# A change to a kernel

A Trainium2 kernel in raw Bass. Each change is traced through the code before it is run; then its result is given, and at the end why.

## The inputs

From the reference program:

~~~python
D_MODEL = 1024
BATCH = 1
SEQ = 256
DEPTH = 1
CONV_DIM = 512
CONV_WIDTH = 31
GLA_HEADS = 4
GLA_DK = 128
GLA_DV = 256
GLA_LOWRANK = 16
GLA_TAU = 16.0
GLA_CHUNK = 64
QK_DIM = GLA_HEADS * GLA_DK
V_DIM = GLA_HEADS * GLA_DV
N_BRANCH = 2
N_GROUPS = 4
EXPERTS_PER_GROUP = 8
N_EXPERTS = N_GROUPS * EXPERTS_PER_GROUP
TOP_K = 2
D_EXPERT = 512
EPS = 1e-6
N_MOD = 6
IN_SIZES = (2 * CONV_DIM, QK_DIM, QK_DIM, V_DIM, V_DIM, GLA_LOWRANK, N_BRANCH * D_MODEL)
IN_DIM = 2 * CONV_DIM + 2 * QK_DIM + 2 * V_DIM + GLA_LOWRANK + N_BRANCH * D_MODEL
DEPTH_2 = 2
D_MIX = D_MODEL
HEAD_DIM = 64
RWKV_WIDTH = D_MIX // 2
RWKV_HEADS = RWKV_WIDTH // HEAD_DIM
MOBA_WIDTH = D_MIX - RWKV_WIDTH
MOBA_HEADS = MOBA_WIDTH // HEAD_DIM
DECAY_LORA = 64
ICLR_LORA = 64
GATE_LORA = 128
RWKV_PROJ = 3 * RWKV_WIDTH + DECAY_LORA + ICLR_LORA + GATE_LORA
MOBA_PROJ = 3 * MOBA_WIDTH
D_PROJ = RWKV_PROJ + MOBA_PROJ
LNX_EPS = 64e-5
MOBA_BLOCK = 256
MOBA_TOPK = 3
MOBA_Q_CHUNK = 16
MEM_LEN = 256
def setup_inputs(seed=0):
    out = dict(first_inputs(seed))
    for name, value in second_inputs(seed + 1).items():
        if name != "x":
            out[name + "_2"] = value
    return out
def setup_inputs(seed=0):
    import zlib
    import numpy as np
    out = dict(_drawn_inputs(seed))
    spreads = {}
    factors = {'g_norm1': 3.083,
     'b_dw': 6.805,
     'g_conv_ln': 5.958,
     'b_conv_ln': 8.0,
     'b_conv_pw': 8.0,
     'b_a2': 8.0,
     'g_gla_norm': 5.902,
     'b_router_g': 8.0,
     'b_router_e': 8.0,
     'final_norm_g_2': 2.861,
     'ffn1_norm_g_2': 4.603,
     'mix_norm_g_2': 3.033,
     'rwkv_a0_2': 3.18,
     'rwkv_k_k_2': 4.798,
     'rwkv_k_a_2': 3.936,
     'rwkv_ln_g_2': 5.639,
     'rwkv_ln_b_2': 6.058,
     'xattn_norm_g_2': 8.0,
     'mem_norm_g_2': 8.0,
     'ffn2_norm_g_2': 5.871}
    for name, (base, spread) in spreads.items():
        noise = np.random.default_rng([zlib.crc32(name.encode()), seed]).standard_normal(out[name].shape)
        drawn = base * np.exp(spread * noise) if base else spread * noise
        out[name] = jnp.asarray(drawn.astype(out[name].dtype))
    for name, factor in factors.items():
        out[name] = (out[name] * factor).astype(out[name].dtype)
    return out
~~~

## The kernel

This version passes the check below. Parts that the changes do not touch are left out, as marked.

~~~python
import concourse.bass as bass
from concourse import mybir
import itertools
from contextlib import ExitStack
import numpy as np
F32 = mybir.dt.float32
ALU = mybir.AluOpType
ACT = mybir.ActivationFunctionType
AX = mybir.AxisListType
P = 128
SEQ = 256
D = 1024
KD = D // P
# ... lines 14 to 19 left out
GH, GDK, GDV, LOWRANK, TAU = 4, 128, 256, 16, 16.0
NG, EPG, NE, DE = 4, 8, 32, 512
DEPTH_2 = 2
W = 512
HD = 64
NH = 8
RB = 32
XH, XHD = 4, 256
# ... lines 28 to 31 left out
EYE = 0
ONES = 1
LEV = 2
UPPER = 9
UPPER_EQ = 10
# ... lines 37 to 41 left out
C_LEV = 1
# ... lines 43 to 70 left out
NDIST = 3 * P
# ... lines 72 to 111 left out
def build(nc, a, out):
    ctx = ExitStack()
    with ctx:
# ... lines 115 to 118 left out
        bank = [ctx.enter_context(nc.psum_tensor(f"bank{n}", [P, 512], F32)) for n in range(8)]
        x = sb("x", [NT, D])
        xT = sb("xT", [KD, SEQ])
        xs = sb("xs", [NT, D])
        ring = sb("ring", [SLOTS, SLOT])
        K = sb("K", [NCONST, P])
# ... lines 125 to 129 left out
        eye = K[:, EYE, :]
# ... lines 131 to 152 left out
        def flat(t):
            return t.rearrange("p a b -> p (a b)")
# ... lines 155 to 242 left out
        def gained_by_act(act, e, gain):
            for k in (0, 1, 4, 5):
                act.wait_ge(tr_full, 4 * e + (k // 2 + 1))
                nc.scalar.activation(xT[:, k, :], tr_bank(k), ACT.Copy, scale=gain[:, k:k + 1]).then_inc(xT_act, 1)
            act.wait_ge(x_ready, e - 1)
            row_sums()
        def gained_by_dve(dve, e, gain):
            for k in (2, 3, 6, 7):
                dve.wait_ge(tr_full, 4 * e + (k // 2 + 1))
                nc.vector.tensor_scalar(xT[:, k, :], tr_bank(k), gain[:, k:k + 1], None, ALU.mult).then_inc(xT_dve, 1)
# ... lines 253 to 270 left out
        AT = sb("AT", [3, GH * P], mix)
# ... lines 272 to 421 left out
        qm = sb("qm", [4, SEQ], moba)
        km = sb("km", [4, SEQ], moba)
        vm = sb("vm", [NT, W], moba)
        sm = sb("sm", [2, 384], moba)
        pmT = sb("pmT", [2, 384], moba)
# ... lines 427 to 433 left out
        mats = ExitStack()
# ... lines 435 to 442 left out
        X = pT[:, 8:12, :].rearrange("p (c a) t -> p c (a t)", c=2)
# ... lines 444 to 463 left out
        bias_dram = nc.dram_tensor("bias_by_distance", (NH, P, NDIST), F32)
# ... lines 465 to 486 left out
        at_s = sem("at_s")
        mb_sb = sem("mb_sb")
        at_max = sem("at_max")
        at_e = sem("at_e")
        at_p = sem("at_p")
        at_t = sem("at_t")
        at_tc = sem("at_tc")
        at_o = sem("at_o")
# ... lines 495 to 545 left out
        def sync1(sp):
# ... lines 547 to 553 left out
            def read(key):
# ... lines 555 to 559 left out
                elif kind == "in":
                    sp.wait_ge(proj_full, {4: 13, 5: 15}.get(n, 2 * n + 2 if n < 4 else G_R + 2 * (n - 6) + 2))
# ... lines 562 to 579 left out
            def expert_piece(e2, p):
                m, half, e = p // 4, (p // 2) % 2, p % 2
                if m < 2:
                    src = a[("w1", "w3")[m]][0, e2 + e].rearrange("(p k) n -> p k n", p=P)
                    sp.dma_start(up_rows(p), src[:, 4 * half:4 * half + 4, :]).then_inc(moe_full[p // 2], 16)
                else:
                    src = a["w2"][0, e2 + e].rearrange("(p k) n -> p k n", p=P)
                    sp.dma_start(down_rows(p), src[:, 2 * half:2 * half + 2, :]).then_inc(moe_full[p // 2], 16)
# ... lines 588 to 651 left out
        def tensor1(pe):
# ... lines 653 to 669 left out
            def ada_mm(i):
                pe.wait_ge(ada_acc, i - 3)
                pe.wait_ge(ada_taken, i - 3)
                if 6 <= i < 10:
                    hs = slice((i % 2) * 64, (i % 2) * 64 + 64)
# ... lines 675 to 752 left out
            for g in range(G_N):
                project(g)
                for kind, n in after[g]:
# ... lines 756 to 759 left out
                    else:
# ... lines 761 to 764 left out
                        for k in range(4):
                            src = cz[:, k, :] if n == 0 else zpad[:, k, 0:SEQ]
# ... lines 767 to 783 left out
            for g in range(4):
                t, hp = g // 2, g % 2
                for c in range(2):
# ... lines 787 to 789 left out
                    hs = slice(h * P, (h + 1) * P)
# ... lines 791 to 840 left out
        def scalar1(act):
# ... lines 842 to 846 left out
            for i in range(4):
# ... lines 848 to 850 left out
                nc.scalar.activation(acc[:, i % 2, :], bank[6 + i % 2][:, :], ACT.Copy).then_inc(ada_copied, 1)
# ... lines 852 to 864 left out
            nc.scalar.activation(a1T[0:LOWRANK, :], b[0:LOWRANK, 0:SEQ], ACT.Copy).then_inc(proj_act, 1)
# ... lines 866 to 879 left out
            for g in range(G_V, G_N):
                b = full(g)
                if g < G_R:
                    half = (g - G_V) // 2
                    nc.scalar.activation(v[:, (g - G_V) % 2, half * 512:(half + 1) * 512], b[:, :],
                                         ACT.Copy).then_inc(proj_act, 1)
                else:
                    m = 2 * (g - G_R)
                    dst, kind = (srT[:, m:m + 2, :], ACT.Silu) if g < G_GATES else (
                        sgT[:, m - 2 * KD // 2:m + 2 - 2 * KD // 2, :], ACT.Sigmoid)
                    nc.scalar.activation(flat(dst), b[:, :], kind).then_inc(proj_act, 1)
# ... lines 891 to 919 left out
            for t, done in enumerate((xs_act, xs_dve)):
                nc.scalar.activation(mem[:, t, :], mem[:, t, :], ACT.Copy, scale=rstd[:, t:t + 1]).then_inc(done, 1)
            act.wait_ge(bd_psum, 1)
            nc.scalar.activation(bydist[0:NH, 0:SEQ], bank[4][0:NH, 0:SEQ], ACT.Copy).then_inc(bd_ready, 1)
# ... lines 924 to 940 left out
        def vector1(dve):
# ... lines 942 to 957 left out
            def ada_take(i):
# ... lines 959 to 962 left out
                elif 6 <= i < 10:
                    hs = slice((i % 2) * 64, (i % 2) * 64 + 64)
                    nc.vector.tensor_copy(mcol[hs, (i - 2) // 2, :], bank[5][hs, 0:KD]).then_inc(ada_taken, 1)
# ... lines 966 to 989 left out
            def convolve(n):
                for tap in itertools.islice(taps, n):
                    for k in range(4):
                        src = zpad[:, k, tap:tap + SEQ]
# ... lines 994 to 1082 left out
            def accumulate(l):
# ... lines 1084 to 1090 left out
                for ch in range(2):
                    ps = bank[6 + ch][:, :].rearrange("p (h t) -> p h t", h=GH)
                    dst = AT[:, ch, :].rearrange("p (h t) -> p h t", h=GH)
# ... lines 1094 to 1117 left out
            def merge(g, bias):
# ... lines 1119 to 1127 left out
                else:
# ... lines 1129 to 1131 left out
                    dst = flat(sgT[:, m:m + 2, :])
                    nc.vector.tensor_tensor(dst, dst, t, ALU.add).then_inc(merged, 1)
# ... lines 1134 to 1165 left out
        def tensor_moe(pe):
            w = slot_w(wait_piece(pe, J1["kv", 0]), KD, 512)
            pe.wait_ge(xT_act, 2)
            def values(t, ks):
                for k in ks:
                    last = nc.tensor.matmul(bank[4 + 2 * t][:, :], gm_first[k][:, t * P:(t + 1) * P], w[:, k, :],
                                            start=(k == 0), stop=(k == KD - 1))
                if ks[-1] == KD - 1:
                    last.then_inc(kv_psum, 1)
# ... lines 1175 to 1316 left out
        def scalar_moe(act):
            def take_values(t):
                act.wait_ge(kv_psum, t + 1)
                nc.scalar.activation(v_out[:, t, 0:512], bank[4 + 2 * t][:, :], ACT.Copy).then_inc(kv_act, 1)
# ... lines 1321 to 1345 left out
        def scalar_gathered(act):
# ... lines 1347 to 1353 left out
            nc.scalar.activation(ye[:, 0, :], y[:, 0, 0:512], ACT.Copy).then_inc(ye_act, 1)
            nc.scalar.activation(whotT[:, 1, :], y[:, 0, 0:NT * P], ACT.Copy).then_inc(whotT_ready, 1)
            gathered(0)
            with act.Fori(0, PAIRS // 2) as i:
                for q in range(2):
# ... lines 1359 to 1363 left out
                    nc.scalar.activation(hTg[:, :], bank[2][:, :], ACT.Copy).then_inc(hT_ready, 1)
                    act.wait_ge(whotT_psum, n + 1)
                    nc.scalar.activation(whotT[:, q, :], bank[3][:, 0:NT * P], ACT.Copy).then_inc(whotT_ready, 1)
                    act.wait_ge(hid_down, n * 2 + 2)
                    nc.scalar.activation(ye[:, 0, :], bank[0][:, :], ACT.Copy).then_inc(ye_act, 1)
# ... lines 1369 to 1587 left out
        N_AT = NH + XH
# ... lines 1589 to 1642 left out
        def sync2(sp):
            def load(s, src, k, n):
                sp.dma_start(slot_w(s, k, n), src).then_inc(w_full[s], 16)
            def ffn(l, n):
# ... lines 1647 to 1649 left out
                for q in range(FB + N_DOWN):
# ... lines 1651 to 1656 left out
                    if q < FB:
                        dst = slot_w(s, KD, 512)
                        sp.dma_start(dst[:, :, 0:256], up[:, :, q * 256:(q + 1) * 256]).then_inc(w_full[s], 16)
# ... lines 1660 to 1713 left out
        def pool2(pool):
            norm_rstd(pool, N_FINAL)
            pool.wait_ge(x_ready, 3)
            src = bass.AP(bias_dram, P - 1, [[NDIST - 1, P], [P * NDIST, NH], [1, SEQ]])
            pool.dma_start(biasT[:, :, :], src).then_inc(bias_loaded, 16)
# ... lines 1719 to 1755 left out
        def tensor2(pe):
            def ffn(l, n):
# ... lines 1758 to 1769 left out
                def turned(g):
                    pe.wait_ge(hid_h, per_piece(f, 1, g, 1))
                    if g:
                        pe.wait_ge(ffn_copied, copied(f, "h", g - 1))
                    for c in range(2):
                        for t in range(NT):
                            last = nc.tensor.transpose(bank[3][:, c * SEQ + t * P:c * SEQ + (t + 1) * P],
                                                       hh[:, t, c * P:(c + 1) * P], eye)
                    last.then_inc(ffn_prod, 1)
                def up(g):
# ... lines 1780 to 1794 left out
                    product("P1", lambda k: xT[:, k, first], lambda k: w[:, k, gate]).then_inc(ffn_prod, 1)
                    pe.wait_ge(hid_g, sums(f, "up_weights", g))
                    product("P2", lambda k: xT[:, 4 + k, first], lambda k: w[:, 4 + k, gate]).then_inc(ffn_prod, 1)
# ... lines 1798 to 1802 left out
                    product("P4", lambda k: xT[:, 4 + k, second], T(4)).then_inc(hid_up, 1)
# ... lines 1804 to 1847 left out
            def project(l, m):
# ... lines 1849 to 1853 left out
                if m < 11:
                    s = wait_piece2(pe, J_MIX + m // 2, l)
                    w = slot_w(s, KD, 512)
                    for c in range(2):
                        col = (m % 2) * 256 + c * P
                        for k in range(KD):
                            if (m, c) == (0, 0):
                                chunk_ready(pe, l, 1, k)
                            last = nc.tensor.matmul(b[:, c * SEQ:(c + 1) * SEQ], w[:, k, col:col + P], xT[:, k, :],
                                                    start=(k == 0), stop=(k == KD - 1))
                else:
                    t = m - 11
                    for part in range(2):
                        s = wait_piece2(pe, J_MIX + 5 + part, l)
                        w = slot_w(s, KD, 512)[:, :, 256:512] if part == 0 else slot_w(s, KD, 256)
                        for k in range(KD):
                            last = nc.tensor.matmul(b[:, part * 256:(part + 1) * 256], xT[:, k, t * P:(t + 1) * P],
# ... lines 1871 to 1880 left out
            def rwkv_operands(l):
                pe.wait_ge(lo_ready, l * 2 + 2)
                pe.wait_ge(proj_dve, l * MP_DVE + (len(BY_DVE) + MP_DVE))
                for g in range(6):
# ... lines 1885 to 1887 left out
                    for c in range(2):
                        m = 2 * pair + c
                        o = bank[g][:, c * SEQ:(c + 1) * SEQ]
                        ms_ = slice(m * P, (m + 1) * P)
                        if kind == 0:
                            last = nc.tensor.matmul(o, lora[0:64, ms_], pT[0:64, 12, :], start=True, stop=True)
                        elif kind == 1:
# ... lines 1895 to 1899 left out
                for t in range(NT):
                    for m in range(4):
                        last = nc.tensor.transpose(bank[6 + t][:, m * P:(m + 1) * P],
                                                   pT[:, 8 + m, t * P:(t + 1) * P], eye)
                    last.then_inc(lora_psum, 1)
            def cross_kv(l, g, ks=range(KD)):
                if ks[0] == 0:
                    if g < 2:
                        pe.wait_ge(lora_act, l * N_LORA + (g + 1))
                    else:
                        pe.wait_ge(kv_act, kv_done(l, g - 4 if l == 0 and g >= 6 else g - 2))
                s = wait_piece2(pe, J_KV + g // 2, l)
                w = slot_w(s, KD, 512)
                if g >= 4:
                    t = g % 2
                    for k in ks:
                        last = nc.tensor.matmul(bank[g % 2][:, :], gm[:, k, t * P:(t + 1) * P], w[:, k, :],
                                                start=(k == 0), stop=(k == KD - 1))
                else:
                    for c in range(2):
                        m = 2 * (g % 2) + c
                        for k in range(KD):
                            last = nc.tensor.matmul(bank[g % 2][:, c * SEQ:(c + 1) * SEQ], w[:, k, m * P:(m + 1) * P],
                                                    gm[:, k, :], start=(k == 0), stop=(k == KD - 1))
                if ks[-1] == KD - 1:
                    last.then_inc(kv_psum, 1)
# ... lines 1926 to 1930 left out
            def mats(l, idx, es=(0, 1)):
                c0, c1 = slice(0, P), slice(P, SEQ)
                def f(name, m, c, rows_):
                    if name == "R2":
                        return R2[rows_, m, :]
                    if name == "KK2":
                        return KK2[rows_, m, :]
                    t = {"B": aT, "KK": kk}.get(name)
                    if t is not None:
                        return t[rows_, m, c]
                    return pT[rows_, m + (4 if name == "K" else 0), c]
                if idx == 2:
                    pe.wait_ge(bonus_ready, l + 1)
                elif idx in MAT_AFTER:
                    by, done = MAT_AFTER[idx]
                    if by == "act":
                        pe.wait_ge(mat_act, l * N_MACT + done)
                    else:
                        pe.wait_ge(mat_dve, l * N_MDVE + done)
                lhs, lc_, rhs, rc_ = MATS[idx]
                if idx in (1, 3):
                    pe.wait_ge(mat_dve, l * N_MDVE + (idx + 3 + es[0]))
                    for e in es:
                        rows_ = slice(e * HD, (e + 1) * HD)
                        for m in range(4):
                            last = nc.tensor.matmul(mat_bank(idx, e)[:, m * P:(m + 1) * P],
                                                    f(lhs, m, (c0, c1)[lc_], rows_), f(rhs, m, (c0, c1)[rc_], rows_),
                                                    start=True, stop=True)
                        last.then_inc(mat_full, 1)
                    return
                for m in range(4):
                    for e in range(2):
                        rows_ = slice(e * HD, (e + 1) * HD)
                        last = nc.tensor.matmul(mat_bank(idx, e)[:, m * P:(m + 1) * P],
                                                f(lhs, m, (c0, c1)[lc_], rows_), f(rhs, m, (c0, c1)[rc_], rows_),
                                                start=True, stop=True)
# ... lines 1967 to 1999 stand in the diff
                pe.wait_ge(fac_ready, l + 1)
# ... lines 2001 to 2026 stand in the diff
                mats(l, 7)
                pe.wait_ge(mb_oc, (l + 1) * 2)
                pe.wait_ge(kv_act, (l + 1) * 8)
                def hcols(h):
                    return slice(h * HD, (h + 1) * HD)
                def blockwise(b, lhs, rhs, ch):
                    for h in range(NH):
                        for r in (low, high):
                            last = nc.tensor.matmul(b[r, hcols(h)], lhs[r, ch, hcols(h)], rhs[r, ch, hcols(h)],
                                                    start=True, stop=True)
                    return last
                for n in range(1, 6):
                    q = l * N_INV + 2 * (n - 1)
                    for ch in range(2):
# ... lines 2041 to 2044 left out
                        blockwise(bank[2 * ch], Lt, X, ch).then_inc(inv_p, 1)
                    for idx in ((10,), (11,), (12,), (4, 8), (5, 9))[n - 1]:
                        mats(l, idx)
# ... lines 2048 to 2053 left out
                vs = [slice((2 * (h % 4) + h // 4) * HD, (2 * (h % 4) + h // 4 + 1) * HD) for h in range(NH)]
                first, cross_, second = slice(0, P), slice(P, 2 * P), slice(2 * P, 3 * P)
                for ch in range(2):
                    pe.wait_ge(inv_xs, l * N_INV + 8 + ch + 1)
                    for h in range(NH):
                        last = nc.tensor.matmul(bank[2 * ch][low, hcols(h)], Loff[high, ch, hcols(h)],
                                                X[high, ch, hcols(h)], start=True, stop=True)
                    last.then_inc(u_psum, 1)
                mats(l, 13)
# ... lines 2063 to 2067 left out
                for ch in range(2):
                    pe.wait_ge(u_taken, l * N_U + ch + 1)
                    pe.wait_ge(inv_ys, l * N_INV + 8 + ch + 1)
                    for h in range(NH):
                        last = nc.tensor.matmul(bank[2 * ch + 1][low, hcols(h)], Y[low, ch, hcols(h)],
                                                Loff[low, ch, hcols(h)], start=True, stop=True)
# ... lines 2074 to 2080 left out
                def solve(ch, b):
                    for h in range(NH):
                        nc.tensor.matmul(b[low, hcols(h)], XA[:, ch, hcols(h)], RH[:, ch, hcols(h)],
                                         start=True, stop=True)
                        last = nc.tensor.matmul(b[high, hcols(h)], X[:, ch, hcols(h)], RH[:, ch, hcols(h)],
                                                start=True, stop=True)
                    last.then_inc(u_psum, 1)
                def outputs(ms_, kind):
                    for m in ms_:
                        for ch in range(2):
                            for e in range(2):
                                h = 4 * e + m
                                o = bank[m // 2][(low, high)[e], (m % 2) * SEQ:(m % 2 + 1) * SEQ]
# ... lines 2094 to 2122 left out
            def mixer_out(l, half, ks):
                s = wait_piece2(pe, J_MIXOUT + half, l)
                w = slot_w(s, KD, 512)
                for t in range(NT):
                    for k in ks:
                        last = nc.tensor.matmul(bank[4 + 2 * half + t][:, :], xT[:, k, t * P:(t + 1) * P],
                                                w[:, k, :], start=(k == 4), stop=(k == 3))
                    if ks[-1] == 3:
# ... lines 2131 to 2145 left out
            def cross_attention(l):
# ... lines 2147 to 2158 left out
                def scores(h):
                    if h == 0:
                        pe.wait_ge(kv_loaded, (l + 1) * 32)
                    pe.wait_ge(xq_act, l * 4 + (h + 1))
                    if h >= 2:
                        pe.wait_ge(at_e, l * N_AT + (NH + h - 1))
                    for t in range(NT):
                        for c in range(2):
                            last = nc.tensor.matmul(bank[4 + h % 2][:, t * SEQ:(t + 1) * SEQ],
                                                    qx[:, 2 * h + c, t * P:(t + 1) * P], kx[:, 2 * h + c, :],
                                                    start=(c == 0), stop=(c == 1))
                    last.then_inc(at_s, 1)
                def turned(h):
                    pe.wait_ge(at_p, l * N_AT + (NH + h + 1))
                    if h >= 2:
                        pe.wait_ge(at_tc, l * N_AT + (NH + h - 1))
                    for t in range(NT):
                        for m in range(2):
                            last = nc.tensor.transpose(bank[6 + h % 2][:, m * SEQ + t * P:m * SEQ + (t + 1) * P],
                                                       sx[:, h % 2, t * SEQ + m * P:t * SEQ + (m + 1) * P], eye)
                    last.then_inc(at_t, 1)
                def values(h):
                    pe.wait_ge(at_tc, l * N_AT + (NH + h + 1))
                    for c in range(2):
                        for m in range(2):
                            last = nc.tensor.matmul(bank[h][:, c * SEQ:(c + 1) * SEQ],
                                                    vx[:, m, h * XHD + c * P:h * XHD + (c + 1) * P],
                                                    pxT[:, h % 2, m * SEQ:(m + 1) * SEQ],
                                                    start=(m == 0), stop=(m == 1))
                    last.then_inc(at_o, 1)
# ... lines 2189 to 2241 left out
        def scalar2(act, st):
            def ffn(l, n):
# ... lines 2244 to 2249 left out
                def copy(dst, src):
                    nc.scalar.activation(dst, src, ACT.Copy).then_inc(ffn_copied, 1)
                def silu(t, src):
                    nc.scalar.activation(fs[:, t, :], src, ACT.Silu, scale=rstd[:, t:t + 1]).then_inc(hid_silu, 1)
                def turned(g):
                    act.wait_ge(ffn_prod, prod(f, "turned", g))
                    copy(fh[:, g, :], bank[3][:, :])
# ... lines 2257 to 2263 left out
                for g in range(1, FB):
# ... lines 2265 to 2268 left out
                    turned(g - 1)
# ... lines 2270 to 2274 left out
                turned(FB - 1)
                for n_, name in enumerate(("P1", "P5")):
                    act.wait_ge(ffn_prod, prod(f, name))
                    copy(flat(part[:, 2 * n_:2 * n_ + 2, :]), bank[BANK_OF[name]][:, :])
            def take_spread(l, where):
                act.wait_ge(r_psum, l + 1)
                nc.scalar.activation(R[:, :], where[:, 0:SEQ], ACT.Copy).then_inc(r_ready, 1)
            def mixer(l):
# ... lines 2283 to 2285 left out
                for k in range(4):
                    st(nc.scalar.activation(kk[:, k, :], pT[:, 4 + k, :], ACT.Copy,
# ... lines 2288 to 2293 left out
                for m in range(11, 13):
                    act.wait_ge(proj_full, l * MP + (G_N + m + 1))
                    nc.scalar.activation(vm[:, m - 11, :], bank[m % 8][:, :], ACT.Copy,
# ... lines 2297 to 2307 left out
                for g in range(6):
# ... lines 2309 to 2316 left out
                    else:
                        last = nc.scalar.activation(flat(gT[:, 2 * pair:2 * pair + 2, :]), bank[g][:, :], ACT.Copy)
                    last.then_inc(lora_act, 1)
                for t in range(NT):
                    act.wait_ge(lora_psum, l * N_LORA + (t + 7))
                    nc.scalar.activation(vt[:, t, :], bank[6 + t][:, :], ACT.Copy).then_inc(lora_act, 1)
# ... lines 2323 to 2328 left out
                def expo(h):
                    act.wait_ge(at_max, l * N_AT + (h + 1))
                    o = 4 * (h % 2)
                    nc.scalar.activation(sm[:, h % 2, 0:P], sm[:, h % 2, 0:P], ACT.Exp,
                                         bias=small[:, 8 + o:9 + o], accum_out=small[:, 16 + o:17 + o])
                    nc.scalar.activation(sm[:, h % 2, P:384], sm[:, h % 2, P:384], ACT.Exp,
                                         bias=small[:, 9 + o:10 + o],
                                         accum_out=small[:, 17 + o:18 + o]).then_inc(at_e, 1)
                def take_kv(g):
                    act.wait_ge(kv_psum, kv_done(l, g))
                    dst = flat(k_out[:, 2 * g:2 * g + 2, :]) if g < 4 else v_out[:, g % 2, (g // 2 - 2) * 512:
                                                                                 (g // 2 - 1) * 512]
                    nc.scalar.activation(dst, bank[g % 2][:, :], ACT.Copy).then_inc(kv_act, 1)
# ... lines 2342 to 2361 stand in the diff
                        act.wait_ge(k_stored, (l + 1) * 16)
                        act.wait_ge(v_stored, (l + 2) * 16)
                    for e in range(2):
                        act.wait_ge(mat_full, mat_done(l, idx, e))
                        dst = four(Noff, e) if idx == 4 else four((Luk, Mrb, Mrk)[idx - 5], e)[:, :, P:2 * P]
                        nc.scalar.activation(dst, heads4(mat_bank(idx, e)[:, :]), ACT.Copy).then_inc(mat_act, 1)
                def take_u(nth, dst, src, scale=1.0):
                    act.wait_ge(u_psum, l * N_U + nth)
                    nc.scalar.activation(dst, src, ACT.Copy, scale=scale).then_inc(u_taken, 1)
                low = slice(0, HD)
                for ch in range(2):
                    act.wait_ge(inv_xs, l * N_INV + 8 + ch + 1)
                    nc.scalar.activation(XA[low, ch, :], X[low, ch, :], ACT.Copy)
                    take_u(ch + 1, Loff[low, ch, :], bank[2 * ch][low, :], -1.0)
                take_u(3, RH[:, 0, :], bank[4][:, :], -1.0)
                for ch in range(2):
                    take_u(ch + 4, X[low, ch, :], bank[2 * ch + 1][low, :])
# ... lines 2379 to 2381 left out
                for n in range(2):
                    act.wait_ge(yy_psum, l * 2 + n + 1)
                    nc.scalar.activation(flat(xT[:, 2 * n:2 * n + 2, :]), bank[n][:, :], ACT.Copy).then_inc(yy_taken, 1)
                for n in range(2):
                    act.wait_ge(gn_xc, l * 2 + (n + 1))
                    nc.scalar.activation(xs[:, 0, n * 512:(n + 1) * 512], flat(xT[:, 2 * n:2 * n + 2, :]),
                                         ACT.Square).then_inc(gn_sq, 1)
                for n in range(2):
                    act.wait_ge(heads_psum, l * N_HEADS + (n + 7))
                    st(nc.scalar.activation(xs[:, 1, n * 512:(n + 1) * 512], bank[2 + n][:, :], ACT.Ln,
                                            scale=1.0 / HD, bias=lnx_eps[:, 0:1]))
# ... lines 2393 to 2396 left out
                for k in range(4):
                    act.wait_ge(gn_norm, l * 2 + (k // 2 + 1))
                    last = nc.scalar.activation(xT[:, k, :], xT[:, k, :], ACT.Identity,
# ... lines 2400 to 2403 left out
            def cross(l):
                gained_by_act(act, l * 4 + 6, column(lc, C2, "xattn_g"))
                for g in range(4):
                    act.wait_ge(xq_psum, l * 4 + (g + 1))
                    nc.scalar.activation(flat(qx[:, 2 * g:2 * g + 2, :]), bank[g][:, :], ACT.Copy,
                                         scale=XHD ** -0.5).then_inc(xq_act, 1)
                act.wait_ge(rstd_ready, l * 4 + 7)
                def expo(h):
                    act.wait_ge(at_max, l * N_AT + (NH + h + 1))
                    if h >= 2:
                        act.wait_ge(at_t, l * N_AT + (NH + h - 1))
                    for t in range(NT):
                        ts = slice(t * SEQ, (t + 1) * SEQ)
                        o = 4 * (h % 2) + t
                        last = nc.scalar.activation(sx[:, h % 2, ts], bank[4 + h % 2][:, ts], ACT.Exp,
                                                    bias=xsm[:, o:o + 1], scale=rstd[:, t:t + 1],
                                                    accum_out=xsm[:, o + 2:o + 3])
                    last.then_inc(at_e, 1)
                def out(h):
                    act.wait_ge(at_o, l * N_AT + (NH + h + 1))
                    nc.scalar.activation(flat(xT[:, 2 * h:2 * h + 2, :]), bank[h][:, :], ACT.Copy).then_inc(xa_oc, 1)
                expo(0)
                for h in range(XH):
                    if h + 1 < XH:
                        expo(h + 1)
                    if h == 2:
                        out(1)
                    act.wait_ge(at_t, l * N_AT + (NH + h + 1))
                    if h >= 2:
                        act.wait_ge(at_o, l * N_AT + (NH + h - 1))
                    nc.scalar.activation(pxT[:, h % 2, :], bank[6 + h % 2][:, :], ACT.Copy).then_inc(at_tc, 1)
                    if h == 1:
                        out(0)
                    elif h == 2:
                        act.wait_ge(out_psum, xo_done(l, "P1"))
                        nc.scalar.activation(flat(part[:, 0:2, :]), bank[XO_BANK["P1"]][:, :], ACT.Copy).then_inc(xa_oc, 1)
# ... lines 2440 to 2448 left out
        def vector2(dve, st):
            def ffn(l, n):
# ... lines 2451 to 2457 left out
                x11, x12, x21, x22 = (xT[:, 4 * b:4 * b + 4, t * P:(t + 1) * P] for t in range(NT) for b in range(2))
# ... lines 2459 to 2596 left out
            def mixer(l):
# ... lines 2598 to 2622 left out
                for m in range(7, 11):
                    t, n = (qm, m - 7) if m < 9 else (km, m - 9)
                    take(m, t[:, 2 * n:2 * n + 2, :], HD ** -0.5 if m < 9 else None)
# ... lines 2626 to 2630 left out
                for m in range(4):
                    for ch in range(2):
                        cs = slice(ch * P, (ch + 1) * P)
# ... lines 2634 to 2674 left out
                def logits(h):
                    dve.wait_ge(at_s, l * N_AT + (h + 1))
                    b = bank[4 + h % 2]
                    o = 8 + 4 * (h % 2)
                    st(nc.vector.tensor_tensor(sm[:, h % 2, 0:P], b[:, 0:P], biasT[:, h, P:SEQ], ALU.add))
                    nc.vector.tensor_tensor(sm[:, h % 2, P:384], b[:, P:384], biasT[:, h, :],
                                            ALU.add).then_inc(mb_sb, 1)
                    dve.wait_ge(mb_sb, l * NH + (h + 1))
                    nc.vector.tensor_reduce(small[:, o:o + 1], sm[:, h % 2, 0:P], AX.X, ALU.max, negate=True)
                    nc.vector.tensor_reduce(small[:, o + 1:o + 2], sm[:, h % 2, P:384], AX.X, ALU.max,
                                            negate=True).then_inc(at_max, 1)
                def probs(h):
                    dve.wait_ge(at_e, l * N_AT + (h + 1))
                    o = 16 + 4 * (h % 2)
                    st(nc.vector.reciprocal(small[:, o + 2:o + 4], small[:, o:o + 2]))
                    st.sync()
                    st(nc.vector.tensor_scalar(sm[:, h % 2, 0:P], sm[:, h % 2, 0:P], small[:, o + 2:o + 3], None,
                                               ALU.mult))
                    nc.vector.tensor_scalar(sm[:, h % 2, P:384], sm[:, h % 2, P:384], small[:, o + 3:o + 4], None,
                                            ALU.mult).then_inc(at_p, 1)
                def blk(n):
                    return blocks[:, n, :].unsqueeze(1).to_broadcast([P, NH, HD])
                def eight(t, ch):
                    return t[:, ch, :].rearrange("p (h t) -> p h t", t=HD)
                def diagonal(idx, e, dst, mask):
                    ch = idx // 2
                    src = heads4(mat_bank(idx, e)[:, :])
                    d = eight(dst, ch)
                    dve.wait_ge(mat_full, mat_done(l, idx, e))
                    for r, c in ((slice(0, HD), slice(0, HD)), (slice(HD, P), slice(HD, P))):
                        last = nc.vector.tensor_tensor(d[r, 4 * e:4 * e + 4, :], src[r, :, c],
                                                       blocks[r, mask, :].unsqueeze(1).to_broadcast([HD, 4, HD]),
                                                       ALU.mult)
                    if mask == C_LOWER:
                        r = slice(HD, P)
                        last = nc.vector.tensor_copy(eight(Loff, ch)[r, 4 * e:4 * e + 4, :], src[r, :, 0:HD])
                    last.then_inc(mat_dve, 1)
                def masked(idx):
                    dst, at, mask = {8: (Luk, 0, UPPER), 9: (Luk, 2, UPPER), 10: (Mrb, 0, UPPER_EQ),
# ... lines 2714 to 2717 left out
                    for e in range(2):
                        dve.wait_ge(mat_full, mat_done(l, idx, e))
                        nc.vector.tensor_tensor(four(dst, e)[:, :, at * P:(at + 1) * P],
                                                heads4(mat_bank(idx, e)[:, :]),
                                                K[:, mask, :].unsqueeze(1).to_broadcast([P, 4, P]),
                                                ALU.mult).then_inc(mat_dve, 1)
                def inverse_start(ch):
                    dve.wait_ge(mat_dve, l * N_MDVE + 2 * ch + 6)
                    st(nc.vector.tensor_tensor(eight(Y, ch), eight(Lt, ch), blk(C_LEVT), ALU.mult))
                    st(nc.vector.tensor_tensor(eight(X, ch), blk(C_EYE), eight(X, ch), ALU.subtract))
                    st.sync()
                    nc.vector.tensor_tensor(eight(Y, ch), blk(C_EYE), eight(Y, ch), ALU.subtract).then_inc(inv_init, 1)
# ... lines 2730 to 2742 stand in the diff
                                                           flat(pT[:, 8 + 2 * n:10 + 2 * n, :]), ALU.mult)
                        last.then_inc(bonus_ready, 1)
                        dve.wait_ge(fac_ready, l + 1)
                        dve.wait_ge(bonus_ready, l + 1)
# ... lines 2747 to 2757 stand in the diff
                        dve.wait_ge(inv_p, q + ch + 1)
                        nc.vector.tensor_tensor(eight(Pm, ch),
                                                bank[2 * ch][:, :].rearrange("p (h t) -> p h t", t=HD),
                                                blk(C_LEV + n), ALU.mult).then_inc(inv_pm, 1)
                    masked((10, 11, 12, 8, 9)[n - 1])
                    if n == 5:
                        nc.vector.memset(XA[HD:P, :, :], 0.0)
                    if n == 1:
                        dve.wait_ge(inv_init, l * 2 + 2)
                    else:
                        dve.wait_ge(inv_xs, q)
                        dve.wait_ge(inv_ys, q)
                    for ch in range(2):
                        dve.wait_ge(inv_x, q + ch + 1)
                        nc.vector.tensor_tensor(X[:, ch, :], X[:, ch, :], bank[2 * ch][:, :],
# ... lines 2773 to 2777 left out
                for n in range(2):
                    dve.wait_ge(heads_psum, l * N_HEADS + (n + 5))
                    t = flat(xT[:, 2 * n:2 * n + 2, :])
                    nc.vector.scalar_tensor_tensor(out=t, in0=bank[n][:, :], scalar=-1.0 / HD, in1=t,
                                                   op0=ALU.mult, op1=ALU.add).then_inc(gn_xc, 1)
                for n in range(2):
                    dve.wait_ge(gn_rs, l * 2 + (n + 1))
                    t = flat(xT[:, 2 * n:2 * n + 2, :])
                    nc.vector.tensor_tensor(t, t, xs[:, 1, n * 512:(n + 1) * 512], ALU.mult).then_inc(gn_norm, 1)
                for n in range(2):
                    dve.wait_ge(gn_aff, l * 2 + (n + 1))
                    t = xT[:, 2 * n:2 * n + 2, :]
# ... lines 2790 to 2793 left out
            def cross(l):
# ... lines 2795 to 2807 left out
                def maxima(h):
                    dve.wait_ge(at_s, l * N_AT + (NH + h + 1))
                    o = 4 * (h % 2)
                    st(nc.vector.tensor_reduce(xsm[:, o:o + 2],
                                               bank[4 + h % 2][:, :].rearrange("p (t m) -> p t m", t=NT),
                                               AX.X, ALU.max, negate=True))
# ... lines 2814 to 2816 left out
                def probs(h):
                    dve.wait_ge(at_e, l * N_AT + (NH + h + 1))
                    o = 4 * (h % 2)
                    st(nc.vector.reciprocal(xsm[:, 8 + o:10 + o], xsm[:, o + 2:o + 4]))
                    st.sync()
                    for t in range(NT):
                        s_ = sx[:, h % 2, t * SEQ:(t + 1) * SEQ]
                        last = nc.vector.tensor_scalar(s_, s_, xsm[:, 8 + o + t:9 + o + t], None, ALU.mult)
                    last.then_inc(at_p, 1)
                maxima(0)
                for h in range(XH):
                    if h + 1 < XH:
                        maxima(h + 1)
                    probs(h)
                x11, x12, x21, x22 = (xT[:, 4 * b:4 * b + 4, t * P:(t + 1) * P] for t in range(NT) for b in range(2))
# ... lines 2832 to 2836 left out
                def add(dst, a_, b_):
                    return nc.vector.tensor_tensor(dst, a_, b_, ALU.add)
                def to_x(t, half, src):
                    xs_ = x[:, t, half * 512:(half + 1) * 512]
                    return add(xs_, xs_, src)
# ... lines 2842 to 2961 left out
~~~

## The check

Each version is built for the chip and then run in the instruction-level simulator with its race detector on. The run must end, and the outputs must be finite and agree with the reference within bounds. A version can fail by a data race, a semaphore race, a deadlock, NaN or inf, wrong values, a read of memory that it has not written, or a refusal by the build. The simulator fills memory that was never written with NaN and refuses most reads of bytes that still belong to an earlier tile.

## Change 1, to the kernel above

~~~diff
--- before.py
+++ after.py
@@ -1967,33 +1967,39 @@
                         if m == 3:
                             last.then_inc(mat_full, 1)
             def moba_attention(l):
-                def scores(h):
-                    r = slice((h % 2) * 64, (h % 2) * 64 + 64)
-                    if h >= 2:
-                        pe.wait_ge(mb_sb, l * NH + (h - 1))
-                    b = bank[4 + h % 2]
-                    nc.tensor.matmul(b[:, 0:P], qm[r, h // 2, 0:P], km[r, h // 2, 0:P], start=True, stop=True)
-                    nc.tensor.matmul(b[:, P:384], qm[r, h // 2, P:SEQ], km[r, h // 2, :],
-                                     start=True, stop=True).then_inc(at_s, 1)
-                def turned(h):
-                    pe.wait_ge(at_p, l * N_AT + (h + 1))
-                    if h >= 2:
-                        pe.wait_ge(at_tc, l * N_AT + (h - 1))
-                    b = bank[6 + h % 2]
-                    for c, (dst, src) in enumerate(((0, 0), (P, P), (2 * P, 2 * P))):
-                        last = nc.tensor.transpose(b[:, dst:dst + P], sm[:, h % 2, src:src + P], eye)
-                    last.then_inc(at_t, 1)
-                def values(h):
-                    pe.wait_ge(at_tc, l * N_AT + (h + 1))
-                    r = slice((h % 2) * 64, (h % 2) * 64 + 64)
-                    o = bank[2 + h // 4][r, ((h // 2) % 2) * SEQ:((h // 2) % 2 + 1) * SEQ]
-                    hs = slice(h * 64, (h + 1) * 64)
-                    nc.tensor.matmul(o, vm[:, 0, hs], pmT[:, h % 2, 0:SEQ], start=True, stop=False)
-                    nc.tensor.matmul(o[:, P:SEQ], vm[:, 1, hs], pmT[:, h % 2, SEQ:384],
-                                     start=False, stop=True).then_inc(at_o, 1)
+                def half(h):
+                    return slice((h % 2) * HD, (h % 2) * HD + HD)
+                def scores(p):
+                    if p:
+                        pe.wait_ge(mb_sb, l * NH + 2 * p)
+                    heads = (2 * p, 2 * p + 1)
+                    for h in heads:
+                        nc.tensor.matmul(bank[4 + h % 2][:, 0:P], qm[half(h), p, 0:P], km[half(h), p, 0:P],
+                                         start=True, stop=True)
+                    for h in heads:
+                        nc.tensor.matmul(bank[4 + h % 2][:, P:384], qm[half(h), p, P:SEQ], km[half(h), p, :],
+                                         start=True, stop=True).then_inc(at_s, 1)
+                def turned(p):
+                    pe.wait_ge(at_p, l * N_AT + (2 * p + 2))
+                    if p:
+                        pe.wait_ge(at_tc, l * N_AT + 2 * p)
+                    for h in (2 * p, 2 * p + 1):
+                        for c in range(3):
+                            last = nc.tensor.transpose(bank[6 + h % 2][:, c * P:(c + 1) * P],
+                                                       sm[:, h % 2, c * P:(c + 1) * P], eye)
+                        last.then_inc(at_t, 1)
+                def values(p):
+                    pe.wait_ge(at_tc, l * N_AT + (2 * p + 2))
+                    heads = (2 * p, 2 * p + 1)
+                    o = bank[2 + p // 2][:, (p % 2) * SEQ:(p % 2 + 1) * SEQ]
+                    for h in heads:
+                        nc.tensor.matmul(o[half(h), :], vm[:, 0, h * HD:(h + 1) * HD], pmT[:, h % 2, 0:SEQ],
+                                         start=True, stop=False)
+                    for h in heads:
+                        nc.tensor.matmul(o[half(h), P:SEQ], vm[:, 1, h * HD:(h + 1) * HD], pmT[:, h % 2, SEQ:384],
+                                         start=False, stop=True).then_inc(at_o, 1)
                 pe.wait_ge(lora_act, (l + 1) * N_LORA)
                 scores(0)
-                scores(1)
                 cross_kv(l, 1)
                 bonus(l)
                 cross_kv(l, 2)
@@ -2001,26 +2007,27 @@
                 mats(l, 0)
                 mats(l, 2)
                 cross_kv(l, 3)
-                low, high = range(0, 4), range(4, KD)
+                quarters = [range(n, n + 2) for n in range(0, KD, 2)]
                 if l == 0:
-                    fill = {0: [(6, low)], 1: [(6, range(4, 6))], 2: [(6, range(6, KD))], 3: [(7, range(0, 2))],
-                            4: [(7, range(2, 4))], 5: [(7, range(4, 6))], 6: [(7, range(6, KD))]}
+                    fill = [((6 + p // 2, quarters[2 * (p % 2)]), (6 + p // 2, quarters[2 * (p % 2) + 1]))
+                            for p in range(NH // 2)]
                 else:
-                    fill = {0: [(4, low), (4, high)], 1: [(5, low)], 2: [(5, high)], 3: [(6, low)], 4: [(6, high)],
-                            5: [(7, low)], 6: [(7, high)]}
-                for h in range(NH):
-                    if h == 0:
+                    fill = [((4 + p, range(0, 4)), (4 + p, range(4, KD))) for p in range(NH // 2)]
+                for p in range(NH // 2):
+                    if p == 0:
                         pe.wait_ge(mat_dve, l * N_MDVE + 4)
-                    turned(h)
-                    if h + 2 < NH:
-                        scores(h + 2)
-                    if h == 4:
+                    turned(p)
+                    if p < NH // 2 - 1:
+                        scores(p + 1)
+                    if 0 < p < 3:
+                        mats(l, 2 * p - 1, (1,))
+                    cross_kv(l, *fill[p][0])
+                    if p == 2:
                         pe.wait_ge(mat_dve, l * N_MDVE + 8)
-                    values(h)
-                    for g, ks in fill.get(h, ()):
-                        cross_kv(l, g, ks)
-                    if h < 4:
-                        mats(l, 1 + 2 * (h // 2), (h % 2,))
+                    values(p)
+                    cross_kv(l, *fill[p][1])
+                    if p < 2:
+                        mats(l, 2 * p + 1, (0,))
             def rwkv_heads(l):
                 low, high = slice(0, HD), slice(HD, P)
                 mats(l, 6)
@@ -2342,20 +2349,25 @@
                 for g in range(3):
                     take_kv(g)
                 expo(0)
+                expo(1)
                 take_kv(3)
-                for h in range(NH):
-                    if h + 1 < NH:
-                        expo(h + 1)
-                    act.wait_ge(at_t, l * N_AT + (h + 1))
-                    if h >= 2:
-                        act.wait_ge(at_o, l * N_AT + (h - 1))
-                    nc.scalar.activation(pmT[:, h % 2, :], bank[6 + h % 2][:, 0:384], ACT.Copy).then_inc(at_tc, 1)
-                    if h % 2 and (l or h > 3):
-                        take_kv(4 + h // 2)
-                    if h % 4 == 3:
-                        act.wait_ge(at_o, l * N_AT + (h + 1))
-                        m = 4 + 2 * (h // 4)
-                        nc.scalar.activation(flat(xT[:, m:m + 2, :]), bank[2 + h // 4][:, :],
+                for p in range(NH // 2):
+                    for h in (2 * p, 2 * p + 1):
+                        act.wait_ge(at_t, l * N_AT + (h + 1))
+                        if p:
+                            act.wait_ge(at_o, l * N_AT + (h - 1))
+                        nc.scalar.activation(pmT[:, h % 2, :], bank[6 + h % 2][:, 0:384], ACT.Copy).then_inc(at_tc, 1)
+                    if p < NH // 2 - 1:
+                        expo(2 * p + 2)
+                        expo(2 * p + 3)
+                    if l:
+                        take_kv(4 + p)
+                    elif p % 2:
+                        take_kv(6 + p // 2)
+                    if p % 2:
+                        act.wait_ge(at_o, l * N_AT + (2 * p + 2))
+                        m = 4 + 2 * (p // 2)
+                        nc.scalar.activation(flat(xT[:, m:m + 2, :]), bank[2 + p // 2][:, :],
                                              ACT.Copy).then_inc(mb_oc, 1)
                 for idx in (6, 7, 4, 5):
                     if idx == 4:
@@ -2730,13 +2742,11 @@
                 dve.wait_ge(bias_loaded, 16)
                 dve.wait_ge(mem_loaded, 64)
                 logits(0)
-                for h in range(NH):
-                    if h + 1 < NH:
-                        if h >= 1:
-                            dve.wait_ge(at_t, l * N_AT + h)
-                        logits(h + 1)
-                    probs(h)
-                    if h == 0:
+                logits(1)
+                for p in range(NH // 2):
+                    probs(2 * p)
+                    probs(2 * p + 1)
+                    if p == 0:
                         for n in range(2):
                             dve.wait_ge(heads_psum, l * N_HEADS + (n + 3))
                             last = nc.vector.tensor_tensor(flat(bon[:, 2 * n:2 * n + 2, :]), bank[6 + n][:, :],
@@ -2747,11 +2757,15 @@
                         for ch in range(2):
                             for e in range(2):
                                 diagonal(2 * ch, e, Lt, C_LOWER)
-                    elif h <= 4:
-                        ch, e = (h - 1) // 2, (h - 1) % 2
-                        diagonal(2 * ch + 1, e, X, C_LEV)
-                        if e == 1:
-                            inverse_start(ch)
+                    if p < NH // 2 - 1:
+                        dve.wait_ge(at_t, l * N_AT + (2 * p + 2))
+                        logits(2 * p + 2)
+                        logits(2 * p + 3)
+                    if 0 < p < 3:
+                        diagonal(2 * p - 1, 1, X, C_LEV)
+                        inverse_start(p - 1)
+                    if p < 2:
+                        diagonal(2 * p + 1, 0, X, C_LEV)
                 for n in range(1, 6):
                     q = l * N_INV + 2 * (n - 1)
                     for ch in range(2):
~~~

### Trace

1. The hunks in order.
 - PE `moba_attention`, first hunk: `scores`, `turned` and `values` now take a pair p. Banks 4/5, 6/7 and 2/3; semaphores `mb_sb`, `at_s`, `at_p`, `at_tc`, `at_t`, `at_o`; `scores(1)` leaves the prologue.
 - PE, second hunk: `fill` becomes a list of two pieces per pair, and the loop runs over four pairs. `mats(l, 1/3, ...)` and the `mat_dve` 4 and 8 waits move.
 - ACT: `expo(1)` goes before `take_kv(3)`; the loop is paired over `pmT`, `at_tc`, `take_kv` and `mb_oc`.
 - DVE: logits and probs are paired; `diagonal` on idx 1 and 3 and `inverse_start` move; `sm`, `small`, `X`, `mat_dve`.

2. Operands and names. `half(h)` gives partitions 0:64 or 64:128, the old `r`. `bank[2 + p // 2]` with `(p % 2) * SEQ` equals the old indices for h = 2p and 2p+1. Transposes still cover columns 0, 128 and 256. `low, high` go from this function, but `rwkv_heads` defines its own. `fill` entries are pairs for `cross_kv(l, *fill[p][0])`, and ranges support `ks[0]` and `ks[-1]`. All shapes are old shapes.

3. Do the interleaved score matmuls collide? Head 2p uses rows 0:64 into bank 4, head 2p+1 rows 64:128 into bank 5. The Trainium skill's PSUM page forbids two row tiles in one bank at once; here each row tile has its own bank. Matmuls on PE start and complete in program order by the tensor-engine page, so `at_s` = 2p+1 means both matmuls of bank 4 are done. Overwriting waits `mb_sb` at 2p, that is, both earlier `logits` reads. Closed.

4. Do the interleaved `values` groups destroy each other? Sequence for p=0: start on partitions 0:64 of bank 2, start on 64:128, then accumulate on each. The PSUM page clears written bits per bank × 32-partition quadrant, so head 1's start touches quadrants 2 and 3 only; head 0's accumulate on columns 128:256 still finds its bits set. At p=1 the start clears bits of bank 2 again, but the p=0 groups are finished and data stays. These are different column tiles with full contraction rows, which may share a bank. Closed.

5. PE start. `scores(0)` brings `at_s` to 2, then `cross_kv` 1, `bonus`, `cross_kv` 2, the `fac_ready` wait, `mats` 0 and 2, `cross_kv` 3. `mats(l, 2)` waits `bonus_ready`, which DVE now raises after `probs(1)`. Could that cycle? `probs(1)` needs `at_e` 2, from `expo(1)`, which stands after `take_kv(2)` and before `take_kv(3)`. `take_kv(2)` needs only `cross_kv(l, 2)`, already issued on PE; `expo(1)` needs `logits(1)`, which needs `at_s` 2. Had `take_kv(3)` come first there would be a cycle; the added `expo(1)` line avoids it.

6. Layer-relative walk, first pair. DVE: `probs` 0 and 1 give `at_p` 2; the bonus product; four diagonals give `mat_dve` 4; then it waits `at_t` 2. PE: passes `mat_dve` 4 and `at_p` 2, `turned(0)` gives `at_t` 2; `scores(1)` needs `mb_sb` 2, met. DVE runs logits 2 and 3 after `at_s` 3 and 4, then `diagonal(1, 0)`. ACT copies both `pmT` halves (`at_tc` 2), then `expo` 2 and 3 need `at_max` 4. PE `values(0)` needs `at_tc` 2, then `mats(l, 1, (0,))` waits 1+3+0 = 4. DVE then reaches `mat_dve` 5.

7. Middle pair p=1. PE `turned(1)` needs `at_p` 4 (probs 2 and 3, whose `at_e` 4 is raised before ACT takes any further bank) and `at_tc` 2. `scores(2)` needs `mb_sb` 4, met. `mats(l, 1, (1,))` waits 1+3+1 = 5, met. DVE: `at_t` 4, logits 4 and 5, `diagonal(1, 1)` gives 6; `inverse_start(0)` waits 6, met; `diagonal(3, 0)` needs the matmul at the end of PE's p=1, which waits 3+3+0 = 6, met. `values(1)` before it needs `at_tc` 4, from ACT copies needing `at_t` 3 and 4 and `at_o` 1 and 2. `mat_dve` becomes 7.

8. Pair p=2. PE `turned(2)` (`at_p` 6, `at_tc` 4), `scores(3)` (`mb_sb` 6), `mats(l, 3, (1,))` waits 7, met. Then PE waits `mat_dve` 8: DVE gets there after `probs` 4 and 5, `at_t` 6 and logits 6 and 7, all issued earlier on PE. `inverse_start(1)` waits 8, met. Last pair: `turned(3)` with `at_p` 8, `values(3)` with `at_tc` 8. ACT's final `at_o` 8 and `mb_oc` 2 follow. No cycle. The order of `mats` is still 0, 2, 1e0, 1e1, 3e0, 3e1, so `mat_done` counts hold.

9. Which bank do `mats` 1 and 3 use? `mat_bank` is left out. The passing code wrote them while banks 0/1 served `cross_kv`, 2 held heads 0 to 3, 4/5 scores and 6/7 transposes, and waited 8 just before the first write of bank 3; that leaves bank 3. Each half waits for the previous diagonal, so row tiles e=0 and e=1 never overlap there. New first write of bank 3 is `values(2)`, after the 8 wait. Closed.

10. SBUF reuse. `logits(2p+2)` and `(2p+3)` rewrite both `sm` halves after `at_t` 2p+2, when both heads are transposed. `pmT[:, h % 2, :]` is rewritten after `at_o` h-1: h=2 waits 1, h=3 waits 2, h=4 waits 3. `at_o` rises at each head's last matmul, and PE completes in order. `small` alternates 8–11/12–15 and 16–19/20–23 by h%2; `expo(2)` rewrites columns 16 and 17 after `at_max` 3, later on DVE than `probs(0)`, whose reciprocal is tracked and synced. Closed.

11. Transposes: `turned(p)` overwrites banks 6/7 after `at_tc` 2p. The bonus product read them before the diagonals that bring `mat_dve` to 4, which PE waits for. ACT reads bank 6 at an odd `at_t` while PE writes bank 7; separate banks.

12. `cross_kv` pieces. Layer 0: group 6 over k 0–7 across p=0 and 1, group 7 across p=2 and 3, in order, `kv_psum` at k=7. ACT takes 6 at p=1 and 7 at p=3, after `expo`, which depends on nothing later. Layer 1: groups 4 to 7 each in one pair, ACT takes 4+p; group 6 waits for group 4's copy, done in ACT's p=0; group 7 waits for 5's, in p=1. The order of groups and weight slots is unchanged. SP's slot waits are left out; the printed uses keep their order.

13. Totals per layer: `at_s`, `at_max`, `at_e`, `at_p`, `at_t`, `at_tc`, `at_o` and `mb_sb` each gain 8, `mb_oc` 2, as later offsets by NH expect. `xT[:, 4:6, :]` is written after `at_o` 4, as before.

14. Weighing. No printed line yields a fault. The riskiest new access is the pair of interleaved accumulation groups in one bank, closed by `o[half(h), :]`, which puts them in different quadrants; the riskiest new wait is DVE's `probs(1)` before the bonus, closed by `expo(1)` standing ahead of `take_kv(3)`. The forecast is a pass, with the unseen `mat_bank` and slot waits as the remaining doubt.

Verdict before the run: it passes the check (chance of passing: 88 in 100).

### Result

The version passed the check. It also gave the right result on a Trainium2 chip.

## Why change 1 passed

A near version deadlocked:

~~~text
DeadlockException: Deadlock detected!
simulate(): machine quiescent with 54 timeline(s) still parked — deadlock:
  core 0 I-10020: parked on SemWait { wait: SyncWait { sync_type: semaphore, id: 217, ant_name: Some("at_e"), wait_mode: sem_ge_imm, wait_value: Some(2), wait_reg: None }, receive_overhead_ns: 7 }
  core 0 I-292: parked on SemWait { wait: SyncWait { sync_type: semaphore, id: 245, ant_name: Some("kv_psum"), wait_mode: sem_ge_imm, wait_value: Some(6), wait_reg: None }, receive_overhead_ns: 0 }
[cut]
~~~

From that version to this one:

~~~diff
--- before.py
+++ after.py
@@ -2350,6 +2350,6 @@
                     take_kv(g)
                 expo(0)
+                expo(1)
                 take_kv(3)
-                expo(1)
                 for p in range(NH // 2):
                     for h in (2 * p, 2 * p + 1):
~~~

The place most easily broken is the first pair. In the DVE's program `probs(1)` now stands ahead of the bonus product, and `probs` waits `at_e, l * N_AT + (h + 1)`, which is 2 in layer 0. Only `expo(1)` on ACT makes the second increment. The added line `expo(1)` before `take_kv(3)` keeps this right: it needs `logits(1)`, hence `at_s` 2, and PE's `scores(0)` gives that before `cross_kv(l, 3)`.

The near version puts `take_kv(3)` before `expo(1)`. Its message shows `at_e` parked at 2, which is `probs(1)`, and `kv_psum` parked at 6, by its low instruction number one of SP's slot waits, the same count that `take_kv(3)` waits for: two values from the earlier `tensor_moe` plus groups 0 to 3. The rest is cut. The third link is likely PE in `mats(l, 2)`, at `pe.wait_ge(bonus_ready, l + 1)`, which precedes `cross_kv(l, 3)`. DVE raises `bonus_ready` only after `probs(1)`, so the three queues form a ring.

In the kernel before the change only `probs(0)` preceded the bonus, and `expo(0)` preceded `take_kv(3)`, so `expo(1)` could come later. The deciding rule comes from the code: a wait holds everything behind it on its queue, so its increment must not depend on anything behind it.

The trace in hindsight. The forecast was right. Step 5 decided it: it derived the ring through `bonus_ready`, `probs(1)`, `expo(1)`, `take_kv(3)` and `cross_kv(l, 3)`, and named the added `expo(1)` line as what avoids it, which the near version's message bears out. No step that the verdict rests on is false; only step 1 slips, listing the `mat_dve` 4 wait among those that move, while its line is unchanged and still stands just before the first `turned`. Step 9 inferred the bank of `mats` 1 and 3 with `mat_bank` left out, and step 12 rested on slot waits that are left out. The pass settles both doubts for the simulator, and the correct chip result agrees, though one right result does not prove every timing safe.

To carry over. When a change pairs loop steps so that one engine needs a second item before an unrelated signal, check on each other engine that the item's producer stands ahead of any wait which depends on that signal.
